# A change to a kernel

A Trainium2 kernel in raw Bass. Each change is traced through the code before it is run; then its result is given, and at the end why.

## The inputs

From the reference program:

~~~python
D_MODEL = 2048
BATCH = 1
SEQ = 256
DEPTH = 1
GRID_W = 64
CTX_LEN = 256
HEAD_DIM = 128
NA_HEADS = 8
RET_HEADS = 8
NA_WIDTH = NA_HEADS * HEAD_DIM
RET_WIDTH = RET_HEADS * HEAD_DIM
MIX_WIDTH = NA_WIDTH + RET_WIDTH
WIN_ROWS = 8
WIN_COLS = 16
RET_CHUNK = 128
ROPE_BASE = 10000.0
N_EXPERTS = 16
EXPERT_FF = 1024
CAPACITY_FACTOR = 2
N_MOD = 6
EPS = 1e-6
NEG_INF = -1e30
KV_COLS = 2 * NA_WIDTH + 2 * RET_WIDTH
IN_COLS = KV_COLS + NA_WIDTH + 2 * RET_WIDTH
LAT_SPLITS = (NA_WIDTH, 2 * NA_WIDTH, 2 * NA_WIDTH + RET_WIDTH, KV_COLS, KV_COLS + NA_WIDTH, KV_COLS + NA_WIDTH + RET_WIDTH)
CTX_KV_SPLITS = (NA_WIDTH, 2 * NA_WIDTH, 2 * NA_WIDTH + RET_WIDTH)
CTX_Q_SPLITS = (NA_WIDTH, NA_WIDTH + RET_WIDTH)
kernel_name = 'hybrid_natten_retention_ecmoe_dit_block'
_drawn_inputs = setup_inputs
def setup_inputs(seed: int = 0) -> dict:
    key = jax.random.key(seed)
    ks = jax.random.split(key, 24)
    f32 = jnp.float32
    def nrm(k, shape, scale):
        return jax.random.normal(k, shape, f32) * scale
    gamma0 = 1.0 - 2.0 ** (-5.0 - jnp.arange(RET_HEADS, dtype=f32))
    decay_logit = jnp.log(gamma0) - jnp.log1p(-gamma0)
    return {
        'x': nrm(ks[0], (BATCH, SEQ, D_MODEL), 1.0),
        'c': nrm(ks[1], (BATCH, D_MODEL), 1.0),
        'ctx': nrm(ks[2], (BATCH, CTX_LEN, D_MODEL), 1.0),
        'c_ctx': nrm(ks[3], (D_MODEL,), 1.0),
        'w_mod': nrm(ks[4], (DEPTH, D_MODEL, N_MOD * D_MODEL), 0.5 * D_MODEL ** -0.5),
        'b_mod': nrm(ks[5], (DEPTH, N_MOD * D_MODEL), 0.02),
        'norm_mix_w': 1.0 + nrm(ks[6], (DEPTH, D_MODEL), 0.02),
        'norm_ffn_w': 1.0 + nrm(ks[7], (DEPTH, D_MODEL), 0.02),
        'w_in': nrm(ks[8], (DEPTH, D_MODEL, IN_COLS), D_MODEL ** -0.5),
        'na_rpb': nrm(ks[9], (DEPTH, NA_HEADS, 2 * WIN_ROWS - 1, 2 * WIN_COLS - 1), 0.1),
        'ret_decay_fwd': decay_logit[None] + nrm(ks[10], (DEPTH, RET_HEADS), 0.1),
        'ret_decay_bwd': decay_logit[None] + nrm(ks[11], (DEPTH, RET_HEADS), 0.1),
        'ret_gn_w': 1.0 + nrm(ks[12], (DEPTH, RET_WIDTH), 0.02),
        'w_out': nrm(ks[13], (DEPTH, MIX_WIDTH, D_MODEL), MIX_WIDTH ** -0.5),
        'w_router': nrm(ks[14], (DEPTH, D_MODEL, N_EXPERTS), D_MODEL ** -0.5),
        'w_gate': nrm(ks[15], (DEPTH, N_EXPERTS, D_MODEL, EXPERT_FF), D_MODEL ** -0.5),
        'w_up': nrm(ks[16], (DEPTH, N_EXPERTS, D_MODEL, EXPERT_FF), D_MODEL ** -0.5),
        'w_down': nrm(ks[17], (DEPTH, N_EXPERTS, EXPERT_FF, D_MODEL), EXPERT_FF ** -0.5),
        'final_norm_w': 1.0 + nrm(ks[18], (D_MODEL,), 0.02),
    }
def setup_inputs(seed=0):
    import zlib
    import numpy as np
    out = dict(_drawn_inputs(seed))
    spreads = {}
    factors = {'b_mod': 3.121,
     'norm_mix_w': 8.0,
     'norm_ffn_w': 8.0,
     'na_rpb': 25.631,
     'ret_gn_w': 8.0,
     'final_norm_w': 8.061}
    for name, (base, spread) in spreads.items():
        noise = np.random.default_rng([zlib.crc32(name.encode()), seed]).standard_normal(out[name].shape)
        drawn = base * np.exp(spread * noise) if base else spread * noise
        out[name] = __import__('jax').numpy.asarray(drawn.astype(out[name].dtype))
    for name, factor in factors.items():
        out[name] = (out[name] * factor).astype(out[name].dtype)
    return out
~~~

## The kernel

This version passes the check below. Parts that the changes do not touch are left out, as marked.

~~~python
from contextlib import ExitStack
import concourse.bass as bass
import numpy as np
from concourse import mybir
F32 = mybir.dt.float32
F32R = mybir.dt.float32r
BF16 = mybir.dt.bfloat16
ALU = mybir.AluOpType
ACT = mybir.ActivationFunctionType
AX_X = mybir.AxisListType.X
P = 128
D = 2048
KC = D // P
# ... lines 14 to 19 left out
E = 16
FF = 1024
CAP = 32
# ... lines 23 to 25 left out
NB = len(BLOCKS)
NO = D // 512
MOD_BEFORE = 8
PAIRED = 2
# ... lines 30 to 36 left out
MOD_SUMS[6, KC - 1] = ASIDE
MOD_FINISH = {((b, k + 1) if k + 1 < KC else (b + 1, 0)): i for (b, k), i in MOD_SUMS.items()}
# ... lines 39 to 46 stand in the diff
    return slice(P * k, P * k + P)
def is_direct(b):
# ... lines 49 to 51 left out
def place(b, k):
    return 2 * k + b if b < PAIRED else CHUNKS * b + k
# ... lines 54 to 63 left out
def stream_items():
    items = []
# ... lines 66 to 72 stand in the diff
            items.append(("w", b, q))
            for k in range(4 * q, 4 * q + 4):
                if (b, k) in MOD_AT and MOD_AT[b, k][1] % 2 == 0:
                    i, c = MOD_AT[b, k]
                    items.append(("mod", i, c // 2))
    return items
# ... lines 79 to 85 stand in the diff
    return place(b, 4 * q + 3) - AHEAD
def host_constants():
# ... lines 88 to 120 left out
def build(nc, x, x_cols, cond, w_mod_a, w_mod_b, b_row, w_in, rpb, w_out,
          w_gate, w_up, w_down, w_down_last, fw, k_decay, k_small, k_late, out):
    es = ExitStack()
    def at(name, kib, shape, dt=F32):
        return nc.alloc_sbuf_tensor_at(name, [P, *shape], dt, offset=16512 + int(kib * 1024))
    ring = at("ring", 0, [8, 2048])
# ... lines 127 to 133 left out
    sq = at("sq", 64, [4, D])
    uh = at("uh", 64, [KC, 512], F32R)
    mh = at("mh", 64, [KC, SEQ], F32R)
# ... lines 137 to 142 stand in the diff
    h2n = at("h2n", 112, [2, D])
    acc = at("acc", 112, [2, D])
    early = at("early", 112, [4096])
# ... lines 146 to 153 left out
    ohr = at("ohr", 156, [2, 512])
# ... lines 155 to 159 left out
    tmp = at("tmp", 172, [4, 512])
# ... lines 161 to 165 left out
    tri = at("tri", 183, [P])
# ... lines 167 to 173 stand in the diff
    fwb = at("fwb", 190, [D])
# ... lines 175 to 182 left out
    csT = more("csT", [KC, 32])
    ones = more("ones", [P])
# ... lines 185 to 187 left out
    cin = more("cin", [2, KC])
# ... lines 189 to 192 left out
    rs = more("rs", [8])
    mhalf = more("mhalf", [8])
    nmax = more("nmax", [4])
    psumm = more("psumm", [4])
# ... lines 197 to 213 left out
    stat = at("stat", 172, [4, 512])
# ... lines 215 to 226 left out
    bank = [es.enter_context(nc.psum_tensor(f"bank{i}", [P, 512], F32)) for i in range(8)]
    def sem(name):
        return es.enter_context(nc.semaphore(name))
    consts_in = sem("consts_in")
    rows_in = sem("rows_in")
    cond_in = sem("cond_in")
# ... lines 233 to 236 left out
    tok_in = [sem(f"tok_in{t}") for t in range(4)]
# ... lines 238 to 243 stand in the diff
    act_link, dve_link, pool_link = sem("act_link"), sem("dve_link"), sem("pool_link")
    squares, folded, token_sq = sem("squares"), sem("folded"), sem("token_sq")
    mean_sq, rstd_ok, diag_ok, rstd_pe, normed = sem("mean_sq"), sem("rstd_ok"), sem("diag_ok"), sem("rstd_pe"), sem("normed")
    rstd_kept = sem("rstd_kept")
    pool_init, c_act = sem("pool_init"), sem("c_act")
# ... lines 249 to 253 left out
    hi_split, lo_split, chunk_used, tile_done = sem("hi_split"), sem("lo_split"), sem("chunk_used"), sem("tile_done")
# ... lines 255 to 264 left out
    row_bc, row_act, h_ready, h_sq = sem("row_bc"), sem("row_act"), sem("h_ready"), sem("h_sq")
# ... lines 266 to 271 left out
    moe_used, gathered, xg_dve = sem("moe_used"), sem("gathered"), sem("xg_dve")
    gu_act, gu_dve, summed, silu_ok, hid_ok = sem("gu_act"), sem("gu_dve"), sem("summed"), sem("silu_ok"), sem("hid_ok")
    g_pe, g_ok, y_ok, comb, comb_add = sem("g_pe"), sem("g_ok"), sem("y_ok"), sem("comb"), sem("comb_add")
    f_pre, f_out_a = sem("f_pre"), sem("f_out_a")
    f_sq_a, f_mean, f_rstd, f_out = sem("f_sq_a"), sem("f_mean"), sem("f_rstd"), sem("f_out")
# ... lines 277 to 279 left out
    slot, fill, fills, free_at = [], [], [0] * 12, [-99] * 12
# ... lines 281 to 294 left out
    def wait_item(eng, item):
        n = item_at[item]
        eng.wait_ge(ring_full[slot[n]], fill[n])
# ... lines 298 to 304 left out
    before = {}
# ... lines 306 to 310 left out
    def wait_projected(eng, b, t):
        if t == tiles_of(b) - 1 or b == 1:
            eng.wait_ge(chunk_used, place(b, KC - 1) + 1)
# ... lines 314 to 320 left out
    def wait_turned_read(eng, m):
        for b in kq_blocks:
            if n_kq[b] <= m < n_kq[b] + tiles_of(b):
                if BLOCKS[b][0][0] == "k":
                    eng.wait_ge(kq_dve, n_kk[b] + m - n_kq[b] + 1)
                else:
# ... lines 327 to 346 stand in the diff
    def mod_acc(i):
        return (tmp[:, 0:2, :] if i == ASIDE else part[:, :, :]).rearrange("p a n -> p (a n)")
# ... lines 349 to 352 left out
    def _(sp):
        for j in range(4):
            sp.dma_start(xnT[:, 4 * j:4 * j + 4, :].rearrange("p k t -> p (k t)"), x_cols[j]).then_inc(tok_in[j], 16)
        for n, (kind, b, q) in enumerate(items):
            if fill[n] > 16:
                k0, b0, q0 = items[max(i for i in range(n) if slot[i] == slot[n])]
                if k0 == "mod" and b0 < MOD_BEFORE:
                    sp.wait_ge(mod_item_used, 4 * b0 + q0 + 1)
                elif k0 == "mod":
                    sp.wait_ge(mod_mac, KC * (b0 - MOD_BEFORE) + 2 * q0 + 2)
                else:
                    sp.wait_ge(lo_split, place(b0, 4 * q0 + 3) + 1)
# ... lines 365 to 370 left out
            sp.dma_start(slot_buf(slot[n]), src).then_inc(ring_full[slot[n]], 16)
        def expert_item(e, i, at_):
            d = moe_pairs[at_ % RING]
# ... lines 374 to 388 stand in the diff
                    _, b0, q0 = items[max(n for n in range(n_items) if slot[n] == s)]
# ... lines 390 to 413 stand in the diff
            last_down_item(j)
        for i, (t, half) in enumerate(((1, 0), (0, 0), (1, 1), (0, 1))):
            cs = slice(1024 * half, 1024 * half + 1024)
            if i == 1:
                sp.wait_ge(f_out_a, 1)
            else:
                sp.wait_ge(f_out, max(i, 1))
            sp.dma_start(out_v[t][:, cs], h2n[:, t, cs]).then_inc(out_done, 16)
        sp.wait_ge(out_done, 64)
    @block.tensor
    def _(pe):
        mm = nc.tensor.matmul
# ... lines 426 to 453 left out
        def project(b, k, tiles=None):
            cidx = place(b, k)
            if b == 0:
                pe.wait_ge(ul_ok, k + 1)
            if b == NB:
                pe.wait_ge(ml_ok, k + 1)
            pe.wait_ge(lo_split, cidx + 1)
            wh, wl = whl[:, cidx % (AHEAD + 1), 0, :], whl[:, cidx % (AHEAD + 1), 1, :]
            hi, lo = (uh, ul) if b < NB else (mh, ml)
            for t in range(tiles_of(b)) if tiles is None else tiles:
                if k == 0 and before[b, t]:
                    wait_evacuated(pe, *before[b, t])
                ps = bank[bank_of(b, t)][:, :]
                cols = slice(P * t, P * t + P)
                if is_direct(b):
                    n = SEQ if BLOCKS[b][0] == "qn" else 2 * SEQ
                    to = ps[:, query_cols(b, t)] if BLOCKS[b][0] == "qn" else ps
                    shared = b == 1
                    mm(to, wh[:, cols], hi[:, k, 0:n], start=k == 0 and not (shared and t >= 2), stop=False)
                    mm(to, wl[:, cols], hi[:, k, 0:n], start=False, stop=False)
                    last = mm(to, wh[:, cols], lo[:, k, 0:n], start=False, stop=k == KC - 1 and not (shared and t < 2))
                else:
                    mm(ps, hi[:, k, cols], wh, start=k == 0, stop=False)
                    mm(ps, hi[:, k, cols], wl, start=False, stop=False)
                    last = mm(ps, lo[:, k, cols], wh, start=False, stop=k == KC - 1)
                if t == tiles_of(b) - 1:
                    last.then_inc(chunk_used, 1)
                elif k == KC - 1:
                    last.then_inc(tile_done, 1)
# ... lines 483 to 555 left out
                                               pb[:, it, P * hh:P * hh + P], ident)
            last.then_inc(ret_turned, 1)
# ... lines 558 to 565 stand in the diff
            last.then_inc(token_sq, 1)
# ... lines 567 to 574 stand in the diff
        pe.wait_ge(diag_ok, 1)
# ... lines 576 to 592 stand in the diff
                pe.wait_ge(ht_act, cb)
                pe.wait_ge(ht_dve, cb)
            for t in range(2):
                pe.wait_ge(h_ready, 2 * cb + (2 if cb == NO - 1 else t + 1))
# ... lines 597 to 602 left out
        def router_chunks(j):
            if j == 0:
                pe.wait_ge(row_act, 4)
# ... lines 606 to 612 left out
        for b in range(PAIRED, NB + NO):
            for k in range(KC):
# ... lines 615 to 648 left out
                if b == NB + 1 and k == 9:
                    pe.wait_ge(shift_in, 1)
                    pe.wait_ge(ht_act, 1)
                    mm(bank[6][:, 0:E], ones[:, :], shift_sum, start=True, stop=True).then_inc(shift_pe, 1)
                if b >= NB and k == 8:
                    cb = b - NB
                    if cb >= 2:
                        pe.wait_ge(row_act, cb - 1)
                    row_on_all(0, cb, bank[4 + cb % 2][:, :]).then_inc(row_bc, 1)
# ... lines 658 to 660 left out
        router_chunks(NO - 1).then_inc(lg_pe, 1)
        pe.wait_ge(lg_copied, 1)
        for t in range(2):
            last = mm(bank[5][:, E * t:E * t + E], lpart[:, P * t:P * t + P], stack[:, 0:E], start=True, stop=True)
        last.then_inc(r_pe, 1)
        pe.wait_ge(r_dve, 2)
        for t in range(2):
            last = nc.tensor.transpose(bank[0][0:E, P * t:P * t + P], aff[:, t, :], ident)
# ... lines 669 to 676 stand in the diff
                last = nc.tensor.transpose(bank[1][:, E * (2 * i + t):E * (2 * i + t) + E],
                                           affT[0:16, 1 + i, P * t:P * t + P], ident[0:16, 0:16])
# ... lines 679 to 692 left out
        def gather(g, j):
            for k in range(2 * j, 2 * j + 2):
                for t in range(2):
                    last = mm(bank[2 + j % 2][:, P * (k % 2):P * (k % 2) + P], h[:, t, ffn_dims(k)],
                              ohr[:, t, bass.ds(g * P, P)], start=t == 0, stop=t == 1)
            last.then_inc(gathered, 1)
        def combine(g, ei, cb):
            pe.wait_ge(y_ok, g * 16 + (4 * ei + cb + 2))
            pe.wait_ge(comb_add, g * 32 + (8 * ei + max(2 * cb - 2, 1)))
            for t in range(2):
# ... lines 703 to 709 stand in the diff
            for j in range(4):
                buf, full, count = moe_item(g, ei, 8 + j)
                pe.wait_ge(full, count)
                w = buf.rearrange("p (k c) -> p k c", k=2)
                for r in (2 * j, 2 * j + 1):
                    for cb in range(4):
                        quad = (r + cb) % 4
                        last = mm(bank[cb][32 * quad:32 * quad + 32, :], hT[:, r, :], w[:, r % 2, 512 * cb:512 * cb + 512],
                                  start=r < 4, stop=r >= 4)
                last.then_inc(moe_used, 1)
            for cb in range(4):
                combine(g, ei, cb)
# ... lines 722 to 729 stand in the diff
                        quad = 2 * ((r + n) % 2) + kk
                        last = mm(bank[2 * half + n][32 * quad:32 * quad + 32, :], hT[:, 2 * r + kk, :],
                                  w[:, kk, 512 * n:512 * n + 512], start=r < 2, stop=r >= 2)
                last.then_inc(moe_used, 1)
                if j in (5, 6):
                    combine(g, ei, j - 5)
# ... lines 736 to 741 stand in the diff
                for j in range(4):
                    if ei == 0 and m == 0:
# ... lines 744 to 747 left out
                        if j < 3:
# ... lines 749 to 763 stand in the diff
                for t in range(2):
# ... lines 765 to 767 left out
            mm(bank[5][:, 0:SEQ], spread[:, ei, :], tg[:, :], start=True, stop=True).then_inc(g_pe, 1)
# ... lines 769 to 779 left out
        for ei in range(4):
# ... lines 781 to 786 left out
        for ei in range(4):
            expert(3, ei, down_columns if ei == 3 else down_rows)
    @block.scalar
    def _(act):
        a = nc.scalar.activation
        links = [0]
        def link(ins):
            links[0] += 1
            ins.then_inc(act_link, 1)
# ... lines 796 to 808 stand in the diff
            a(lg[:, 2, :], lg[:, 1, :], ACT.Ln, bias=1.0).then_inc(lg_act, 1)
        def mod_part(i):
# ... lines 811 to 813 left out
            a(part[:, i % 2, :], bank[6 + i % 2][:, :], ACT.Copy).then_inc(part_act, 1)
        def split(b, k):
# ... lines 816 to 818 left out
            if cidx > AHEAD:
                act.wait_ge(chunk_used, cidx - AHEAD)
            n = item_at["w", b, k // 4]
            a(whl[:, cidx % (AHEAD + 1), 0, :], slot_buf(slot[n])[:, 512 * (k % 4):512 * (k % 4) + 512], ACT.Copy).then_inc(hi_split, 1)
        def evacuate(b):
            kind = BLOCKS[b][0][0]
            for t in range(0, tiles_of(b), 2):
                wait_projected(act, b, t)
                if is_direct(b):
                    if b >= 3:
                        act.wait_ge(na_score, 8)
                    if kind == "k":
                        a(kT[:, t, :], bank[bank_of(b, t)][:, :], ACT.Copy).then_inc(ev_act, 1)
                    else:
                        a(qT[:, t, :], bank[bank_of(b, t)][:, query_cols(b, t)], ACT.Copy, scale=SCALE).then_inc(ev_act, 1)
# ... lines 834 to 851 left out
                a(dst, bank[bank_of(b, t)][:, :], ACT.Copy).then_inc(ev_act, 1)
        def query_tile(b, t):
            act.wait_ge(kq_turned, n_kq[b] + t + 1)
            src = bank[6 + (n_kq[b] + t) % 2][:, :].rearrange("p (h n) -> p h n", h=4)
            a(qT[:, :, P * t:P * t + P], src, ACT.Copy, scale=SCALE).then_inc(kq_act, 1)
# ... lines 857 to 861 left out
        def na_keep(g, u):
            act.wait_ge(na_turned, 8 * g + u + 1)
            src = bank[6][:, :].rearrange("p (k n) -> p k n", k=4)
            a(pT[:, (u // 2) % 2, :, P * (u % 2):P * (u % 2) + P], src, ACT.Copy).then_inc(na_pt, 1)
        def na_mixed(g, u):
            hn = 4 * g + u // 2
            act.wait_ge(na_out, hn + 1)
            a(mixT[:, hn, :], bank[7][:, 0:SEQ], ACT.Copy).then_inc(na_mix, 1)
# ... lines 870 to 878 left out
        def ret_keep(g, hh):
# ... lines 880 to 884 left out
            a(pb[:, :, P * hh:P * hh + P], src, ACT.Copy).then_inc(ret_kept, 1)
        def ret_mixed(g, half):
            act.wait_ge(ret_turned, g + 1)
            hn = 8 + 4 * g + 2 * half
            a(mixT[:, hn, :], bank[6 + half][:, 0:SEQ], ACT.Copy, scale=gnc[:, hn - 8:hn - 7]).then_inc(ret_mix_a, 1)
        def ahead(cidx):
            b, k = step_at(cidx)
            split(b, k)
            if b == 0:
                if k % 2 == 0:
                    act.wait_ge(a_ready, k // 2 + 1)
                act.wait_ge(normed, k + 1)
                link(a(xnT[:, k, SEQ:512], xnT[:, k, SEQ:512], ACT.Identity, scale=acol[:, 1, k:k + 1],
                       bias=modc[:, 0, k, 1:2]))
                act.wait_ge(u_aff, k + 1)
                a(uh[:, k, :], xnT[:, k, :], ACT.Copy).then_inc(uh_ok, 1)
            if b == NB:
                if k == 0:
                    act.wait_ge(na_mix, 8)
                if k == 8:
                    act.wait_ge(ret_mix_a, 2)
                    act.wait_ge(ret_mix_d, 2)
                if k == 12:
                    act.wait_ge(ret_mix_a, 4)
                    act.wait_ge(ret_mix_d, 4)
                act.wait_ge(chunk_used, CHUNKS * (NB - 1) + k // 2 + 1)
                a(mh[:, k, :], mixT[:, k, :], ACT.Copy).then_inc(mh_ok, 1)
        def keep_stream(cb):
            act.wait_ge(h_turned, cb + 1)
            if cb == 0:
                act.wait_ge(ml_ok, KC)
# ... lines 916 to 927 stand in the diff
        ahead(CHUNKS * PAIRED)
        evacuate(0)
        ahead(CHUNKS * PAIRED + 1)
        for b in range(PAIRED, NB + NO):
            prev = b - 1
            for k in range(KC):
# ... lines 934 to 965 left out
                if prev in RET_BLOCKS and k == 2:
                    act.wait_ge(ev_dve, n_even[prev] + 1)
                    act.wait_ge(ev_act, n_even[prev] + 1)
                    a(gg[:, :, :], gg[:, :, :], ACT.Silu).then_inc(gate_act, 1)
                if b == NB and k == 2:
                    act.wait_ge(chunk_used, CHUNKS * NB)
# ... lines 972 to 980 left out
                if b >= NB and k == 9:
                    cb = b - NB
                    act.wait_ge(row_bc, cb + 1)
                    if cb >= 2:
                        act.wait_ge(h_ready, 2 * (cb - 1))
                    a(part[:, cb % 2, :], bank[4 + cb % 2][:, :], ACT.Copy).then_inc(row_act, 1)
# ... lines 987 to 993 left out
        for t in range(2):
            act.wait_ge(h_ready, 2 * NO - 1 + t)
            a(tmp[:, t, :], h[:, t, 1536:2048], ACT.Square, accum_out=ss[:, 4 * t + 3:4 * t + 4]).then_inc(h_sq, 1)
        keep_stream(NO - 1)
        a(psumm[:, 0:1], mhalf[:, 0:1], ACT.Exp)
        act.wait_ge(r_dve, 1)
        a(aff[:, :, :], aff[:, :, :], ACT.Exp).then_inc(r_act, 1)
# ... lines 1001 to 1007 stand in the diff
            for ei in range(4):
                for m in range(2):
                    act.wait_ge(moe_used, g * 48 + (12 * ei + 4 * m + 4))
                    if m == 0:
                        act.wait_ge(summed, g * 4 + (ei + 1))
                    a(gup[:, 2 * m, :], bank[2 * m][:, :], ACT.Copy).then_inc(gu_act, 1)
                act.wait_ge(summed, g * 4 + (ei + 2))
                act.wait_ge(hid_ok, g * 4 + (ei + 1))
                a(sgate[:, :, :], bank[4][:, 0:SEQ].rearrange("p (f n) -> p f n", f=FC), ACT.Silu).then_inc(silu_ok, 1)
        for i in range(8):
            cb, t = i // 2, i % 2
            act.wait_ge(comb_add, E * 8 - 8 + i + 2)
            a(ring[:, 0, 512 * t:512 * t + 512], h[:, t, 512 * cb:512 * cb + 512], ACT.Square,
              accum_out=ss[:, 4 * t + cb:4 * t + cb + 1]).then_inc(f_sq_a, 1)
            if i >= 1:
                act.wait_ge(f_sq_a, i)
        act.wait_ge(f_pre, 6)
        act.wait_ge(f_rstd, 1)
        a(h2n[:, 0, 0:1024], h2n[:, 0, 0:1024], ACT.Copy, scale=rs[:, 0:1]).then_inc(f_out_a, 1)
    @block.vector
    def _(dve):
        v = nc.vector
        links = [0]
        def link(ins):
            links[0] += 1
            ins.then_inc(dve_link, 1)
# ... lines 1034 to 1040 stand in the diff
        dve.wait_ge(rstd_ok, 1)
        for t in range(4):
            last = v.tensor_scalar(diag[:, P * t:P * t + P], ident, rs[:, t:t + 1], None, ALU.mult)
# ... lines 1044 to 1047 left out
        def normalize(k):
            v.tensor_tensor(xnT[:, k, :], xnT[:, k, :], rstd_b, ALU.mult).then_inc(normed, 1)
# ... lines 1050 to 1057 left out
        def mod_finish(i):
            dve.wait_ge(mod_small, i + 1)
            m = (i - 4) // 2
            if i < MOD_BEFORE:
                for mi in range(2):
                    last = v.tensor_tensor(modc[:, mi, 2 * i:2 * i + 2, :],
                                           bank[6 + i % 2][:, 4 * mi:4 * mi + 4].rearrange("p (k c) -> p k c", c=2),
                                           bcol[:, mi, 2 * i:2 * i + 2].unsqueeze(2).broadcast_to([P, 2, 2]), ALU.add)
                last.then_inc(mod_add, 1)
            elif m in (2, 5):
                if i == MOD_BEFORE:
                    dve.wait_ge(rows_in, 32)
                for half in range(2):
                    r = 32 * (2 * (i % 2) + half)
                    last = v.tensor_tensor(mrow[r:r + 1, m // 3, :], mrow[r:r + 1, m // 3, :], bank[7][r:r + 1, :], ALU.add)
                last.then_inc(mod_add, 1)
            else:
                mi = m - 1
                k0 = 8 * (i % 2)
                v.tensor_tensor(modc[:, mi, k0:k0 + 8, :], bank[7][:, 0:16].rearrange("p (k c) -> p k c", c=2),
                                bcol[:, mi, k0:k0 + 8].unsqueeze(2).broadcast_to([P, 8, 2]), ALU.add).then_inc(mod_add, 1)
        def mod_multiply(i, k):
# ... lines 1080 to 1088 left out
            else:
                dve.wait_ge(mod_mac, KC * (i - MOD_BEFORE) + k)
                ins = v.scalar_tensor_tensor(out=acc, in0=w, scalar=csT[:, k, 0:1], in1=acc, op0=ALU.mult, op1=ALU.add)
            ins.then_inc(mod_mac, 1)
        def norm_scale(i):
            dve.wait_ge(mod_add, i + 1)
            ks = slice(2 * i, 2 * i + 2)
            for c in range(2):
                last = v.scalar_tensor_tensor(out=acol[:, c, ks], in0=modc[:, 1, ks, c], scalar=1.0,
                                              in1=nmc[:, ks], op0=ALU.add, op1=ALU.mult)
            last.then_inc(a_ready, 1)
            dve.wait_ge(a_ready, i + 1)
# ... lines 1101 to 1187 left out
        def ret_gate(g):
            dve.wait_ge(gate_act, g + 1)
            v.tensor_tensor(pb[:, :, :], pb[:, :, :], gg[:, :, :], ALU.mult).then_inc(ret_gated, 1)
        def ret_mixed(g, half):
            dve.wait_ge(ret_turned, g + 1)
            dve.wait_ge(ret_mix_a, 2 * g + half + 1)
            hn = 9 + 4 * g + 2 * half
            v.tensor_scalar(mixT[:, hn, :], bank[6 + half][:, SEQ:512], gnc[:, hn - 8:hn - 7], None, ALU.mult).then_inc(ret_mix_d, 1)
        def router_weights():
            link(v.scalar_tensor_tensor(out=a2[:, :], in0=modc[:, 3, :, 0], scalar=1.0, in1=nfc[:, :], op0=ALU.add, op1=ALU.mult))
            link(v.tensor_tensor(wrb, wr[:, :, :], modc[:, 2, :, 0:1].broadcast_to([P, KC, E]), ALU.mult))
            v.tensor_reduce(shift_sum, wrb.rearrange("p k e -> p e k"), AX_X, ALU.add).then_inc(shift_in, 1)
# ... lines 1200 to 1209 left out
        def residual(cb):
            b = NB + cb
            dve.wait_ge(row_act, cb + 1)
            if cb == 0:
                dve.wait_ge(h_in, 32)
            for t in range(2):
                wait_projected(dve, b, t)
                link(v.tensor_tensor(tmp[:, 2 + t, :], bank[bank_of(b, t)][:, :], part[:, cb % 2, :], ALU.mult))
                v.tensor_tensor(h[:, t, 512 * cb:512 * cb + 512], h[:, t, 512 * cb:512 * cb + 512], tmp[:, 2 + t, :],
                                ALU.add).then_inc(h_ready, 1)
        def ahead(cidx):
            b, k = step_at(cidx)
            if b == 0:
                dve.wait_ge(normed, k + 1)
                v.tensor_scalar(xnT[:, k, 0:SEQ], xnT[:, k, 0:SEQ], acol[:, 0, k:k + 1], modc[:, 0, k, 0:1],
                                ALU.mult, ALU.add).then_inc(u_aff, 1)
            split(b, k)
            if b == 0:
                dve.wait_ge(uh_ok, k + 1)
                v.tensor_tensor(ul[:, k, :], xnT[:, k, :], uh[:, k, :].bitcast(F32), ALU.subtract).then_inc(ul_ok, 1)
            if b == NB:
                dve.wait_ge(mh_ok, k + 1)
                dve.wait_ge(chunk_used, CHUNKS * (NB - 1) + KC // 2 + k // 2 + 1)
                v.tensor_tensor(ml[:, k, :], mixT[:, k, :], mh[:, k, :].bitcast(F32), ALU.subtract).then_inc(ml_ok, 1)
        normalize(0)
# ... lines 1235 to 1253 stand in the diff
        ahead(CHUNKS * PAIRED + 1)
        for b in range(PAIRED, NB + NO):
# ... lines 1256 to 1297 left out
        dve.wait_ge(h_sq, 2 * NO)
        link(v.tensor_reduce(rs[:, 2:4], ss[:, :].rearrange("p (t c) -> p t c", t=2), AX_X, ALU.add))
        v.tensor_scalar(rs[:, 4:6], rs[:, 2:4], 1.0 / D, EPS, ALU.mult, ALU.add).then_inc(mean_sq, 1)
# ... lines 1301 to 1317 left out
        v.tensor_tensor(aff[:, :, :], aff[:, :, :], rmax.unsqueeze(2).broadcast_to([P, 2, E]), ALU.mult).then_inc(r_dve, 1)
# ... lines 1319 to 1326 left out
        v.tensor_scalar(affT[0:E, 2, :], affT[0:E, 0, :], top8[0:E, 31:32], None, ALU.is_equal).then_inc(r_dve, 1)
# ... lines 1328 to 1336 left out
        link(v.tensor_scalar(sels, ps_t, float(CAP), None, ALU.is_le))
        link(v.tensor_tensor(sels, sels, slotm, ALU.mult))
        link(v.tensor_tensor(sels, sels, gts, ALU.add))
        v.tensor_copy(sel_b, sels).then_inc(r_dve, 1)
        dve.wait_ge(r_pe, 5)
        ps_s = bank[5][:, 0:2 * E].rearrange("p (t e) -> p t e", t=2)
# ... lines 1343 to 1349 stand in the diff
        for e in range(4):
            for t in range(2):
                last = v.tensor_scalar(ohr[:, t, CAP * e:CAP * e + CAP], slots, slotm[:, t, e:e + 1], rs[:, t:t + 1],
                                       ALU.is_equal, ALU.mult)
        last.then_inc(r_dve, 1)
        for credit in (y_ok, g_ok, hid_ok, comb_add):
# ... lines 1356 to 1362 stand in the diff
            for t in range(2):
                dve.wait_ge(comb, g * 32 + (8 * ei + 2 * cb + t + 2))
                hs = (acc if into_acc else h)[:, t, 512 * cb:512 * cb + 512]
# ... lines 1366 to 1371 stand in the diff
            into_acc = not isinstance(g, int)
# ... lines 1373 to 1376 left out
        def down_columns(g, ei):
            for half in range(2):
                dve.wait_ge(moe_used, g * 48 + (12 * ei + 4 * half + 12))
# ... lines 1380 to 1383 left out
        def tokens_of(g):
            for j in range(8):
                dve.wait_ge(gathered, g * 8 + (j + 1))
                for k in (2 * j, 2 * j + 1):
                    last = v.tensor_scalar(xg[:, k, :], bank[2 + j % 2][:, P * (k % 2):P * (k % 2) + P], a2[:, k:k + 1],
                                           modc[:, 2, k, 0:1], ALU.mult, ALU.add)
# ... lines 1390 to 1396 stand in the diff
            for m in range(2):
                dve.wait_ge(moe_used, g * 48 + (12 * ei + 4 * m + 4))
# ... lines 1399 to 1405 left out
            v.tensor_tensor(hT[:, :, :], sgate[:, :, :], bank[4][:, SEQ:512].rearrange("p (f n) -> p f n", f=FC),
                            ALU.mult).then_inc(hid_ok, 1)
# ... lines 1408 to 1417 left out
        for ei in range(4):
            expert(3, ei, down_columns if ei == 3 else down_rows)
        dve.wait_ge(comb_add, E * 8 + 1)
# ... lines 1421 to 1426 left out
        v.tensor_scalar(rs[:, 4:6], rs[:, 2:4], 1.0 / D, EPS, ALU.mult, ALU.add).then_inc(f_mean, 1)
        dve.wait_ge(f_pre, 6)
        dve.wait_ge(f_rstd, 1)
        for t, half in ((1, 0), (1, 1), (0, 1)):
            cs = slice(1024 * half, 1024 * half + 1024)
            v.tensor_scalar(h2n[:, t, cs], h2n[:, t, cs], rs[:, t:t + 1], None, ALU.mult).then_inc(f_out, 1)
    @block.gpsimd
    def _(pool):
        gp = nc.gpsimd
        links = [0]
        def link(ins):
            links[0] += 1
            ins.then_inc(pool_link, 1)
# ... lines 1440 to 1446 stand in the diff
            wait_evacuated(pool, b, t)
            if n_rope[b] + t:
                pool.wait_ge(roped, n_rope[b] + t)
            tv = tmp[:, t, :].rearrange("p (h a f e) -> p h a f e", h=4, a=2, f=2)
# ... lines 1451 to 1459 left out
            gp.tensor_tensor(tmp[:, t, :], tmp[:, t, :], ropet[:, :], ALU.add).then_inc(roped, 1)
        def mask(n):
# ... lines 1462 to 1472 left out
            gp.tensor_tensor(wmask[:, n % 2, 0, :], gfb[:, 0, 0:384], gfb[:, 1, 256:640], ALU.add).then_inc(masks, 1)
        for b in range(NB):
# ... lines 1475 to 1479 left out
            if b in RET_BLOCKS:
# ... lines 1481 to 1483 left out
                gp.tensor_tensor(rg[:, :], rg[:, :], mhalf[:, :], ALU.pow).then_inc(ret_rstd, 1)
        pool.wait_ge(mean_sq, 2)
        gp.tensor_tensor(rs[:, 0:2], rs[:, 4:6], mhalf[:, 0:2], ALU.pow).then_inc(rstd_ok, 1)
        pool.wait_ge(moe_used, EARLY + 1)
        gp.memset(acc[:, :, :], 0.0).then_inc(acc_zero, 1)
        pool.wait_ge(fw_in, 16)
        pool.wait_ge(gathered, 32)
        for i in range(6):
            cb, t = i // 2, i % 2
            pool.wait_ge(comb_add, E * 8 - 8 + i + 2)
            cs = slice(512 * cb, 512 * cb + 512)
            gp.tensor_tensor(h2n[:, t, cs], h[:, t, cs], fwb[:, cs], ALU.mult).then_inc(f_pre, 1)
        pool.wait_ge(f_mean, 1)
        gp.tensor_tensor(rs[:, 0:2], rs[:, 4:6], mhalf[:, 0:2], ALU.pow).then_inc(f_rstd, 1)
# ... lines 1498 to 1548 left out
~~~

## The check

Each version is built for the chip and then run in the instruction-level simulator with its race detector on. The run must end, and the outputs must be finite and agree with the reference within bounds. A version can fail by a data race, a semaphore race, a deadlock, NaN or inf, wrong values, a read of memory that it has not written, or a refusal by the build. The simulator fills memory that was never written with NaN and refuses most reads of bytes that still belong to an earlier tile.

## Change 1, to the kernel above

~~~diff
--- before.py
+++ after.py
@@ -39,8 +39,7 @@
 AHEAD = 2
 LAST = AHEAD + 1
 CHUNKS = KC
-EARLY = 2
-SPARE = 7
+SPLIT, SPARE, EARLY = 3, 7, 9
 NA_BLOCKS = {3: 0, 6: 1}
 RET_BLOCKS = {9: 0, 13: 1}
 def ffn_dims(k):
@@ -66,7 +65,7 @@
     for i in range(MOD_BEFORE):
         for q in range(4):
             items.append(("mod", i, q))
-            if (i, q) == (0, 3) or (i in (2, 4, 6) and q == 1):
+            if q == 3 and i % 2 == 0:
                 items += [("w", b, i // 2) for b in range(PAIRED)]
     for b in range(PAIRED, NB + NO):
         for q in range(4):
@@ -79,7 +78,7 @@
 def busy_until(item):
     kind, b, q = item
     if kind == "mod" and b < MOD_BEFORE:
-        return 4 * (b - 1) + q
+        return 4 * b - (5 if q < 2 else 3)
     if kind == "mod":
         b, k = MOD_STEPS[KC * (b - MOD_BEFORE) + 2 * q + 1]
         return place(b, k)
@@ -137,6 +136,7 @@
     ml = at("ml", 80, [KC, SEQ], F32R)
     xg = at("xg", 64, [KC, P])
     m5 = at("m5", 72, [D])
+    halves = [at("half_a", 72, [2048]), at("half_b", 144, [2048])]
     xnT = at("xnT", 96, [KC, 512])
     ul = at("ul", 96, [KC, 512], F32R)
     h = at("h", 96, [2, D])
@@ -167,7 +167,7 @@
     ropet = at("ropet", 184, [512])
     rt = at("rt", 184, [512])
     mrow = at("mrow", 186, [2, 512])
-    oh = at("oh", 186, [2, 512])
+    oh = [at("oh0", 186, [512]), at("oh1", 178, [512])]
     decay = at("decay", 190, [2048])
     wr_pad = at("wr_pad", 168, [KC, 32])
     lpart = at("lpart", 170, [SEQ])
@@ -238,6 +238,7 @@
     ring_full = [sem(f"ring_full{i}") for i in range(12)]
     spare_full = sem("spare_full")
     early_full = sem("early_full")
+    half_full = [sem("half_full_a"), sem("half_full_b")]
     acc_zero = sem("acc_zero")
     h_in = sem("h_in")
     out_done = sem("out_done")
@@ -327,20 +328,24 @@
                     eng.wait_ge(kq_act, n_qq[b] + m - n_kq[b] + 1)
     moe_pairs = [2, 3] + sorted(range(2), key=lambda d: max(free_at[2 * d], free_at[2 * d + 1])) + [4, 5]
     RING = len(moe_pairs)
-    m5_bank = (6, 7, 2, 3)
     def slot_buf(s):
         return ring[:, s, :] if s < 8 else (ring_b if s < 10 else ring_c)[:, s % 2, :]
     def ring_place(i):
-        return i - (i > EARLY) - (i > SPARE)
+        return i - (i > SPLIT) - (i > SPARE) - (i > EARLY)
     def moe_item(g, ei, i):
         first = isinstance(g, int) and g == ei == 0
         if first and i == EARLY:
             return early[:, :], early_full, 16
         if first and i == SPARE:
             return spare[:, :], spare_full, 16
-        n = ring_place(i) if first else i - 2
+        n = ring_place(i) if first else i - 3
         d = moe_pairs[n % RING]
         return pair_buf(d), ring_full[2 * d], g * (16 * 8) + (fills[2 * d] + 16 * (2 * ei + n // RING + 1))
+    def moe_parts(g, ei, i):
+        if isinstance(g, int) and g == ei == 0 and i == SPLIT:
+            return [(halves[s].rearrange("p (k c) -> p k c", k=2), half_full[s], 16) for s in range(2)]
+        buf, full, count = moe_item(g, ei, i)
+        return [(buf.rearrange("p (k c) -> p k c", k=4), full, count)]
     def pair_buf(d):
         both = ring[:, 2 * d:2 * d + 2, :] if d < 4 else (ring_b if d == 4 else ring_c)[:, :, :]
         return both.rearrange("p s c -> p (s c)")
@@ -374,15 +379,14 @@
             src = (w_gate, w_up, w_down)[i // 4][bass.ds(e, 1), i % 4]
             sp.dma_start(pair_buf(d), src.rearrange("a p n -> (a p) n")).then_inc(ring_full[2 * d], 16)
         def last_down_item(j):
-            s = 2 * moe_pairs[(6 + j // 2) % RING] + j % 2
+            s = 2 * moe_pairs[(5 + j // 2) % RING] + j % 2
             sp.dma_start(slot_buf(s), w_down_last[j]).then_inc(ring_full[s], 16)
+        sp.wait_ge(chunk_used, CHUNKS * NB)
+        sp.dma_start(early[:, :], w_down[0, EARLY - 8]).then_inc(early_full, 16)
         sp.wait_ge(ret_out, 8)
         sp.wait_ge(ret_gated, 2)
-        for i in range(SPARE):
-            if i == EARLY:
-                sp.wait_ge(chunk_used, CHUNKS * NB)
-                sp.dma_start(early[:, :], w_gate[0, EARLY]).then_inc(early_full, 16)
-                continue
+        ring_items = [i for i in range(16) if i not in (SPLIT, SPARE, EARLY)]
+        for i in ring_items[:RING]:
             d = moe_pairs[ring_place(i)]
             if d < 2:
                 for s in (2 * d, 2 * d + 1):
@@ -390,24 +394,26 @@
                     sp.wait_ge(lo_split, place(b0, 4 * q0 + 3) + 1)
             if d == 4:
                 sp.wait_ge(chunk_used, CHUNKS * (NB + NO))
+                for s in range(2):
+                    sp.dma_start(halves[s][:, :], w_gate[0, SPLIT][:, 2048 * s:2048 * s + 2048]).then_inc(half_full[s], 16)
             if d == 5:
                 sp.wait_ge(r_pe, 1)
             expert_item(0, i, ring_place(i))
         sp.wait_ge(h_sq, 2 * NO)
         sp.wait_ge(r_pe, 1)
         sp.dma_start(spare[:, :], w_up[0, SPARE - 4]).then_inc(spare_full, 16)
-        for n in range(SPARE + 1, 14):
-            sp.wait_ge(moe_used, n - RING - (1 if ring_place(n) - RING < EARLY else 0))
+        for n in ring_items[RING:]:
+            sp.wait_ge(moe_used, ring_items[ring_place(n) - RING] + 1)
             expert_item(n // 12, n % 12, ring_place(n))
         with sp.Fori(0, E - 2) as e:
-            for n in range(14, 26):
+            for n in range(16, 28):
                 sp.wait_ge(moe_used, e * 12 + (n - RING + 1))
-                if n in (16, 20):
+                if n in (20, 24):
                     sp.sem_inc(down_begun, 1)
-                expert_item(e + n // 12, n % 12, n - 2)
-        for i in range(2, 8):
+                expert_item(e + n // 12, n % 12, n - 3)
+        for i in range(4, 8):
             sp.wait_ge(moe_used, 12 * (E - 1) + i - RING + 1)
-            expert_item(E - 1, i, i - 2)
+            expert_item(E - 1, i, i - 3)
         for j in range(8):
             if j % 2 == 0:
                 sp.wait_ge(moe_used, 12 * (E - 1) + 8 + j // 2 - RING + 1)
@@ -558,8 +564,6 @@
         def row_on_all(m, quad, dst):
             return mm(dst, ones[32 * quad:32 * quad + 1, :], mrow[32 * quad:32 * quad + 1, m, :], start=True, stop=True)
         def token_sums(j):
-            if j == 0:
-                pe.wait_ge(pool_init, 2)
             pe.wait_ge(folded, j + 1)
             for t in range(4):
                 last = mm(bank[5][:, t:t + 1], stat[:, j, P * t:P * t + P], ones[:, 0:1], start=j == t == 0, stop=j == 3 and t == 3)
@@ -567,8 +571,14 @@
         def pair(k):
             for b in range(PAIRED):
                 project(b, k)
+        def keep_clock(n):
+            for _ in range(n):
+                mm(bank[3][:, 0:P], ones[:, :], ones[:, :], start=True, stop=True)
+        pe.wait_ge(pool_init, 2)
+        keep_clock(18)
         for j in range(4):
             token_sums(j)
+            keep_clock(5 if j < 3 else 1)
         pe.wait_ge(c_act, 2)
         mod_item(0, 0)
         mod_item(0, 1)
@@ -576,17 +586,21 @@
         mm(bank[4][:, :], ones[:, :], diag, start=True, stop=True).then_inc(rstd_pe, 1)
         mod_item(0, 2)
         mod_item(0, 3)
+        keep_clock(2)
         mod_sums(0)
+        keep_clock(10)
+        pair(0)
         for i in range(1, MOD_BEFORE):
             mod_item(i, 0)
             mod_item(i, 1)
             if i >= 2:
-                pair(2 * i - 3)
+                pair(2 * i - 2)
             mod_item(i, 2)
             mod_item(i, 3)
-            pair(2 * i - 2)
+            project(0, 2 * i - 1)
             mod_sums(i)
-        for k in range(KC - 3, KC):
+            project(1, 2 * i - 1)
+        for k in range(KC - 2, KC):
             pair(k)
         def turn_stream(cb):
             if cb:
@@ -669,8 +683,6 @@
         last.then_inc(r_pe, 1)
         pe.wait_ge(ht_act, NO)
         pe.wait_ge(ht_dve, NO)
-        for cb in range(4):
-            row_on_all(1, cb, bank[m5_bank[cb]][:, :]).then_inc(row_bc, 1)
         pe.wait_ge(r_dve, 3)
         for i in range(2):
             for t in range(2):
@@ -703,7 +715,6 @@
                 mm((bank[cb] if t else bank[6 + cb % 2])[:, :], gcur[:, P * t:P * t + P], yy[:, cb, :],
                    start=True, stop=True).then_inc(comb, 1)
         pe.wait_ge(r_dve, 6)
-        pe.wait_ge(row_act, NO + 4)
         pe.sem_inc(summed, 1)
         pe.sem_inc(comb, 1)
         def down_rows(g, ei):
@@ -722,8 +733,8 @@
         def down_columns(g, ei):
             for j in range(8):
                 half, r = j // 4, j % 4
-                s = 2 * moe_pairs[(6 + j // 2) % RING] + j % 2
-                pe.wait_ge(ring_full[s], 16 * 8 * g + fills[s] + 16 * (2 * ei + 2) if j % 2 == 0 else fills[s] + 16)
+                s = 2 * moe_pairs[(5 + j // 2) % RING] + j % 2
+                pe.wait_ge(ring_full[s], 16 * 8 * g + fills[s] + 16 * (2 * ei + (5 + j // 2) // RING + 1) if j % 2 == 0 else fills[s] + 16)
                 w = slot_buf(s).rearrange("p (k c) -> p k c", k=2)
                 for n in range(2):
                     for kk in range(2):
@@ -736,6 +747,7 @@
             combine(g, ei, 2)
             combine(g, ei, 3)
         def expert(g, ei, down):
+            first = isinstance(g, int) and g == ei == 0
             if ei:
                 pe.wait_ge(comb_add, g * 32 + (8 * ei + 1))
             for m in range(2):
@@ -749,15 +761,22 @@
                             gather(g, 2 * j + 2)
                         pe.wait_ge(xg_dve, g * 8 + (2 * j + 2))
                     i = 4 * m + j
-                    buf, full, count = moe_item(g, ei, i)
-                    pe.wait_ge(full, count)
-                    w = buf.rearrange("p (k c) -> p k c", k=4)
+                    parts = moe_parts(g, ei, i)
+                    for _, full, count in parts:
+                        pe.wait_ge(full, count)
+                    of = 4 // len(parts)
                     for half in range(2):
                         for kk in range(4):
                             last = mm(bank[2 * m + half][32 * kk:32 * kk + 32, :],
                                       xg[:, 4 * j + kk, CAP * ei:CAP * ei + CAP],
-                                      w[:, kk, 512 * half:512 * half + 512], start=j == 0, stop=j == 3)
+                                      parts[kk // of][0][:, kk % of, 512 * half:512 * half + 512],
+                                      start=j == 0, stop=j == 3)
                     last.then_inc(moe_used, 1)
+                    if first and i in (SPLIT, SPLIT + 2):
+                        for cb in range(i - SPLIT, i - SPLIT + 2):
+                            if cb >= 2:
+                                pe.wait_ge(row_act, NO + cb - 1)
+                            row_on_all(1, cb, bank[6 + cb % 2][:, :]).then_inc(row_bc, 1)
             pe.wait_ge(g_ok, g * 4 + (ei + 1))
             if ei == 0:
                 pe.wait_ge(og_ok, g + 1)
@@ -796,13 +815,15 @@
             act.wait_ge(act_link, links[0])
         act.dma_start(cin[:, :, :].rearrange("p i k -> p (i k)"), cond).then_inc(cond_in, 16)
         act.dma_start(small[:, :], k_small).then_inc(consts_in, 16)
-        act.wait_ge(pool_init, 1)
-        act.wait_ge(cond_in, 16)
-        for i in range(2):
-            a(csT[:, :, i], cin[:, i, :], ACT.Silu).then_inc(c_act, 1)
+        act.wait_ge(pool_init, 3)
+        a(psumm[:, 0:1], mhalf[:, 0:1], ACT.Silu)
         for j in range(4):
             act.wait_ge(tok_in[j], 16)
             a(sq[:, j, :], xnT[:, 4 * j:4 * j + 4, :].rearrange("p k t -> p (k t)"), ACT.Square).then_inc(squares, 1)
+            if j == 1:
+                act.wait_ge(cond_in, 16)
+                for i in range(2):
+                    a(csT[:, :, i], cin[:, i, :], ACT.Silu).then_inc(c_act, 1)
         def decay_logs():
             act.wait_ge(lg_dve, 1)
             link(a(lg[:, 1, :], lg[:, 0, :], ACT.Exp, scale=-1.0))
@@ -916,12 +937,14 @@
             a(hTT[:, 4 * cb:4 * cb + 2, :], bank[0 if cb == NO - 1 else 6][:, :].rearrange("p (k n) -> p k n", k=2),
               ACT.Copy).then_inc(ht_act, 1)
         mod_part(0)
-        for n in range(3):
-            ahead(n)
+        ahead(0)
         for i in range(1, MOD_BEFORE):
+            for n in range(4 * i - 3, 4 * i):
+                ahead(n)
             mod_part(i)
-            for n in range(4 * i - 1, 4 * i + 3):
-                ahead(n)
+            ahead(4 * i)
+        ahead(CHUNKS * PAIRED - 3)
+        ahead(CHUNKS * PAIRED - 2)
         for m in range(2):
             act.dma_start(mrow[0:P:32, m, :], b_row[m]).then_inc(rows_in, 16)
         ahead(CHUNKS * PAIRED - 1)
@@ -1001,7 +1024,7 @@
         act.wait_ge(chunk_used, CHUNKS * (NB + NO))
         for cb in range(4):
             act.wait_ge(row_bc, NO + cb + 1)
-            a(m5[:, 512 * cb:512 * cb + 512], bank[m5_bank[cb]][:, :], ACT.Copy).then_inc(row_act, 1)
+            a(m5[:, 512 * cb:512 * cb + 512], bank[6 + cb % 2][:, :], ACT.Copy).then_inc(row_act, 1)
         with act.Fori(0, 4) as g:
             act.wait_ge(og_pe, g + 1)
             a(tg[:, :], bank[5][:, SEQ:2 * SEQ], ACT.Copy).then_inc(tg_ok, 1)
@@ -1034,7 +1057,8 @@
             dve.wait_ge(dve_link, links[0])
         for j in range(4):
             dve.wait_ge(squares, j + 1)
-            v.tensor_reduce(stat[:, j, :], sq[:, j, :].rearrange("p (k t) -> p t k", k=4), AX_X, ALU.add).then_inc(folded, 1)
+            link(v.tensor_tensor(sq[:, j, 0:1024], sq[:, j, 0:1024], sq[:, j, 1024:2048], ALU.add))
+            v.tensor_tensor(stat[:, j, :], sq[:, j, 0:512], sq[:, j, 512:1024], ALU.add).then_inc(folded, 1)
         dve.wait_ge(token_sq, 4)
         v.tensor_scalar(rs[:, 4:8], bank[5][:, 0:4], 1.0 / D, EPS, ALU.mult, ALU.add).then_inc(mean_sq, 1)
         dve.wait_ge(consts_in, 16)
@@ -1235,19 +1259,20 @@
         normalize(1)
         mod_finish(0)
         norm_scale(0)
-        for n in range(3):
-            ahead(n)
+        ahead(0)
         normalize(2)
         normalize(3)
         for i in range(1, MOD_BEFORE):
-            ahead(4 * i - 1)
-            mod_finish(i)
-            norm_scale(i)
-            for n in range(4 * i, 4 * i + 3):
+            for n in range(4 * i - 3, 4 * i):
                 ahead(n)
             if 2 * i + 2 < KC:
                 normalize(2 * i + 2)
                 normalize(2 * i + 3)
+            mod_finish(i)
+            norm_scale(i)
+            ahead(4 * i)
+        ahead(CHUNKS * PAIRED - 3)
+        ahead(CHUNKS * PAIRED - 2)
         ahead(CHUNKS * PAIRED - 1)
         ahead(CHUNKS * PAIRED)
         evacuate(0)
@@ -1343,7 +1368,7 @@
         link(v.tensor_tensor(slotm, ps_s, sels, ALU.mult))
         def one_hot(e0, n):
             for t in range(2):
-                last = v.tensor_tensor(oh[:, t, CAP * e0:CAP * (e0 + n)].rearrange("p (e s) -> p e s", e=n),
+                last = v.tensor_tensor(oh[t][:, CAP * e0:CAP * (e0 + n)].rearrange("p (e s) -> p e s", e=n),
                                        slotm[:, t, e0:e0 + n].unsqueeze(2).broadcast_to([P, n, CAP]),
                                        slots.unsqueeze(1).broadcast_to([P, n, CAP]), ALU.is_equal)
             return last
@@ -1356,7 +1381,7 @@
             dve.sem_inc(credit, 1)
         link(one_hot(0, E))
         for t in range(2):
-            v.tensor_scalar(ohr[:, t, 4 * CAP:], oh[:, t, 4 * CAP:], rs[:, t:t + 1], None, ALU.mult)
+            v.tensor_scalar(ohr[:, t, 4 * CAP:], oh[t][:, 4 * CAP:], rs[:, t:t + 1], None, ALU.mult)
         def weighted(cb):
             v.tensor_tensor(yy[:, cb, :], bank[cb][:, :], m5[:, 512 * cb:512 * cb + 512], ALU.mult).then_inc(y_ok, 1)
         def scattered(g, ei, cb, into_acc=False):
@@ -1366,6 +1391,7 @@
                 ps = bank[cb] if t else bank[6 + cb % 2]
                 v.tensor_tensor(hs, hs, ps[:, :], ALU.add).then_inc(comb_add, 1)
         def down_rows(g, ei):
+            dve.wait_ge(row_act, NO + 4)
             dve.wait_ge(moe_used, g * 48 + (12 * ei + 12))
             for cb in range(4):
                 weighted(cb)
@@ -1390,7 +1416,7 @@
                 last.then_inc(xg_dve, 1)
             for t in range(2):
                 last = v.tensor_tensor(oha[:, t, :].rearrange("p (e s) -> p e s", e=4),
-                                       oh[:, t, bass.ds(g * P, P)].rearrange("p (e s) -> p e s", e=4),
+                                       oh[t][:, bass.ds(g * P, P)].rearrange("p (e s) -> p e s", e=4),
                                        aff[:, t, bass.ds(g * 4, 4)].unsqueeze(2).broadcast_to([P, 4, CAP]), ALU.mult)
             last.then_inc(og_ok, 1)
         def expert(g, ei, down):
@@ -1440,7 +1466,8 @@
             pool.wait_ge(pool_link, links[0])
         gp.memset(csT[:, :, :], 0.0).then_inc(pool_init, 1)
         gp.memset(ones[:, :], 1.0).then_inc(pool_init, 1)
-        link(gp.memset(mhalf[:, :], -0.5))
+        gp.memset(mhalf[:, :], -0.5).then_inc(pool_init, 1)
+        pool.wait_ge(pool_init, 3)
         pool.wait_ge(mean_sq, 1)
         gp.tensor_tensor(rs[:, 0:4], rs[:, 4:8], mhalf[:, 0:4], ALU.pow).then_inc(rstd_ok, 1)
         def rope(b, t):
~~~

### Trace

1. Hunks in order.
- Constants: `SPLIT, SPARE, EARLY = 3, 7, 9`.
- `stream_items`: the "w" pair for q = i//2 follows mod (i,3), i even.
- `busy_until`: new estimate for early mod items.
- `halves`: half_a at 72 KiB, half_b at 144, 8 KiB each. `oh` splits into 186 and 178.
- `half_full` semaphores. `m5_bank` goes. `ring_place` and `moe_item` are renumbered, and `moe_parts` is added.
- SP: early load moved first, `ring_items`, loop 16..27, `down_begun` at 20 and 24, tail 4..7.
- PE: `keep_clock` in bank 3, new pair order, m5 rows broadcast inside expert 0 into banks 6/7, a `row_act` wait removed.
- ACT: `pool_init` 3, dummy Silu, c_act moved, `ahead` order, m5 copies from banks 6/7.
- DVE: two-step fold, `ahead` order, `oh[t]`, `row_act` wait in `down_rows`.
- Pool: mhalf increments `pool_init`.

2. Start-up semaphores. Pool increments `pool_init` for csT, ones, mhalf in that order on one FIFO queue. PE waits 2 before reading ones; ACT waits 3 before reading mhalf and writing csT; Pool waits 3 before the pow. Each value names one prefix. PE still waits `c_act` 2 before `mod_item(0, 0)`; ACT gives it after two squares, independent of PE.

3. Fold. sq[:, j] is (k t), k = 4, t = 512. The first add gives k0+k2 and k1+k3 in 0:1024 in place at equal addresses; `link` waits on completion; the second add sums the halves. The four-way sum is right. The Trainium skill's Vector engine page warns that queue order alone does not make a same-engine read-after-write safe, and the linked wait supplies that.

4. `keep_clock`. It writes bank[3][:, 0:P] with start=True. Does it clear token sums? Those are in bank 5, and the skill's PSUM page limits a start to its own bank and quadrants. All calls precede `pair(0)`, whose k == 0 starts clear whichever banks it takes; for b == 1 the t < 2 matmuls clear before the t >= 2 ones. No other engine is seen at bank 3 then.

5. Projection order. Chunks: pair(0); then project(0,1), project(1,1); pair(2); project 3; up to pair(12), 13, then 14, 15. Every k once, in `place` order 0..31.

6. Do ACT, DVE and PE deadlock? Trip i=1: ACT does ahead(1,2,3). Chunk 3 needs `chunk_used` 1, given by pair(0). Then `mod_part(1)`, which needs PE's four mod items, issued right after pair(0). project(0,1) needs chunk 2, already split. `mod_sums(1)` leads to DVE's norm_scale(1), which lets ahead(4) (k=2, `a_ready` 2) go. project(1,1) needs chunk 3, already split. Trip i=2: pair(2) uses chunks 4 and 5; ahead(7) needs `chunk_used` 5, met by chunk 4. Last, i=7: 25, 26, 27, mod, 28, then 29, 30, 31. DVE runs the same sequence, and normalize(14), (15) occur at i=6, before ahead(28). No cycle.

7. Stream slots. `busy_until`: from b = 2 on mod (b, q<2) runs after chunk 4b-5, q>=2 after chunk 4b-3, matching PE. Could SP wait on a consumer that needs a later item? With the smallest estimate chosen first, w(0,0) at 4 is reused around mod 3, after `lo_split` of chunk 6 in trip 2. That needs only items up to mod 1. The chooser itself is left out; SP's real waits guard the data in any case.

8. Expert ring numbering. Items 0,1,2,4,5,6,8,10,11,12 take places 0..9; from 10 on the place is i-3. PE expert 1, i=0: n=-3, n%6=3, n//6=-1, count 16*(2-1+1)=32, the second fill of place 9's slot. SP agrees: item 12 waits `moe_used` 5 (item 4). Item 8 waits 1, 10 waits 2, 11 waits 3, 13 waits 6, 14 waits 7, 15 waits 9 (item 8). Loop n=16, e=0: waits 11, item 10 at place 7, slot of place 13. Right.

9. Tail. Last trip e=13, n=27 is global 183 = expert 15, i=3. Then i=4..7, then down pieces from place 5. PE j=0: 384 + 16*7, the 31st fill; place 185//6+1 = 31. j=2: 32nd; 186//6+1 = 32. Odd slots get one fill each. All agree.

10. `down_begun` moves to `n in (20, 24)`. The number of increments stays 28. No printed line waits on it, so no finding can rest on it.

11. Early buffer. SP loads w_down part 1, item 9, after `chunk_used` CHUNKS*NB, when ul (96..128) is finished with. Pool clears acc after `moe_used` 10, so item 9 is used. Expert group 0 adds into acc, behind `acc_zero`.

12. half_a at 72..80 shares bytes with mh and m5. SP waits for the final `chunk_used`, so mh is done. m5 is written by ACT after `row_bc` NO+1, incremented by a row matmul issued after item 3; the skill's TensorE page states that matmuls start and end in program order, so half_a has been read. xg ends at 72. half_b at 144..152: neighbours are left out; ohr begins at 156. No printed buffer overlaps it.

13. `moe_parts`: two views of [2, 1024], kk//2 picks the half, kk%2 the row, with a separate semaphore each. Source columns 0:2048 and 2048:4096 match.

14. m5 rows. After item 3, cb 0 and 1 go to banks 6 and 7; after item 5, cb 2 waits `row_act` NO+1 and cb 3 NO+2, so each bank was copied first. `ht_act` and `ht_dve` NO guard the older readers. ACT reaches these copies after the aff Exp, before `og_pe`; PE needs no ACT result of expert 0 before them. The removed PE wait: combine writes banks 6/7 only after `y_ok`, and `dve.wait_ge(row_act, NO + 4)` stands before `weighted`. That orders both m5's reader and the bank reuse.

15. oh against mrow. Row 1 of mrow (188..190) is now read late; oh0 occupies only 186..188, row 0, whose readers finished before `residual`. oh1 at 178 is tmp[:, 3, :], last touched by DVE's own residual; ACT's squares use tmp[:, 0:2]. Later overlays in the left-out lines are not visible. The indices `oh[t][:, bass.ds(g * P, P)]` fit [128, 512].

16. Weighing. No printed line yields a fault; counts, banks and wait chains agree. The riskiest new access is ACT's m5 write over half_a, closed by `row_bc` coming from a matmul behind item 3. The remaining doubt is half_b's and oh1's unseen neighbours and any waiter on `down_begun`. The forecast is that the version passes.

Verdict before the run: it passes the check (chance of passing: 77 in 100).

### Result

The version failed with a data race.

~~~text
RaceCondition: Single-core race (core 0)
WRITE(ring_49) without proper synchronization with prior op WRITE(ring_49) that updates ring_full0 to 1136, but this WRITE only waited on ring_full0 >= 1120. The prior op is SDMA packets on HWDGE queue of SP (qSPDynamicHW) engines 0,1,2,3,4,5,6,7,8,9,10,11,12,13,14,15 (#367 on engine 0).
Prior Instruction I-602 :  SP DMACopy wait:S[moe_used]>=186 out=[dt.float32@ring_49_set:[[16384, 128], [1, 2048]]] in=[dt.float32@in_w_down_last_set+1572864:[[2048, 128], [1, 2048]]] queue=qSPDynamicHW mode=Copy oob_is_err=True cce_op=AluOpType.bypass single_packet=False ant_dge_precooked=True  update:S[ring_full0]+=16
Current Instruction I-7781 : ACT Activation wait:S[comb_add]>=122 out=[dt.float32@ring_49_set:[[16384, 128], [1, 512]], dt.float32@ss_111_set:[[8, 128], [1, 1]]] in=[dt.float32@h_67_set:[[4096, 128], [1, 512]], 0, 1, 0] func=ActivationFunctionType.Square  update:S[f_sq_a]++1
~~~

## Trying a fix

I-602 waits `moe_used` 186 = 183 + j//2 and reads from 6 * 262144, so it is `last_down_item(6)`; it raises `ring_full0` to 1136. I-7781 is ACT's Square into `ring[:, 0]`: its `comb_add` 122 is i = 0, and it is ordered only behind fill 1120. Changing `6 + j // 2` to `5 + j // 2` moved piece 6 to `moe_pairs[8 % 6]`; the message puts that in slot 0, so `moe_pairs[2]` is 0 and `moe_pairs[3]` is 1. Slot 0 formerly held piece 4. `combine(g, ei, 0)`, behind `comb_add` 122, follows piece 5 and precedes piece 6. In the ring the scratch needs a finished slot: the pieces fill places 5, 0, 1, 2, leaving places 3 and 4; place 3 was last read for item 6 of expert 15. Waiting for piece 6 instead would delay the Square. No other printed line names a ring slot by a constant.

~~~diff
--- before.py
+++ after.py
@@ -1041,5 +1041,5 @@
             cb, t = i // 2, i % 2
             act.wait_ge(comb_add, E * 8 - 8 + i + 2)
-            a(ring[:, 0, 512 * t:512 * t + 512], h[:, t, 512 * cb:512 * cb + 512], ACT.Square,
+            a(ring[:, 2 * moe_pairs[3], 512 * t:512 * t + 512], h[:, t, 512 * cb:512 * cb + 512], ACT.Square,
               accum_out=ss[:, 4 * t + cb:4 * t + cb + 1]).then_inc(f_sq_a, 1)
             if i >= 1:
~~~

Place 183 is item 6 of expert 15, the last fill of that pair. PE waits for its data and raises `moe_used` to 187 behind its matmuls; DVE waits for 192 before the products that lead to `comb_add` 122, so ACT's write is ordered behind both. No count or space changes. The remaining risk is a left-out use of slot 2, or a later fault in the closing lines; both look small. Chance of passing: 88 in 100.

The patched version passed the check.

The run confirms that the scratch in slot 0 was the fault; the patched version was not run on a chip. It is a cure: the Square now writes a slot whose last weights PE has read, with no wait added and no part of the change given up. Left-out lines fill `free_at`, so "Slot 0 formerly held piece 4" rests on the pass of the kernel before the change: with pair 0 at place 3, that kernel would have raced in the same way.

## Why change 1 failed

Scratch may reuse a ring slot only after the load before it has landed and been read, and a load after it must wait for the scratch. Before the change, slot 0's last load was read ahead of `combine(g, ei, 0)` in PE's order, so the wait on `comb_add` covered it.

A chip is exposed too: the Trainium skill's DMA page says that only the full semaphore count means landed data. Squares written after the load and before PE's reads would corrupt weights.

The trace in hindsight. Step 9 is true in what it counts, but it fell short. It recounted the tail's fills ("384 + 16*7, the 31st fill", "All agree") and stopped there. The counts were right, but it silently assumed that SP and PE were the only users of the ring slots near the end. ACT's `a(ring[:, 0, 512 * t:512 * t + 512], ...)` was printed in the kernel and untouched by the diff, and no step visited it.

The printed code pointed to the fault. Under the old formula, piece 6 took place 3, so with pair 0 there the kernel before the change would have had the same unordered writes, and it passed. That pass therefore puts pair 0 at place 2, which the change hands to piece 6, unless the altered estimates had swapped the sort. Step 16's "No printed line yields a fault" is false.

To carry over. When a change rotates which ring slot holds which load, list every other access to those slots' bytes, scratch outputs included. Check that each scratch write is ordered after the reads of the load before it and ahead of any load after it.
